# Gated recurrent block, differential attention and two gated feed-forward layers

A Trainium2 kernel in Tile, and a series of changes to it. Each change is traced through the code, then its result is given.

The kernel keeps the residual stream of 288 tokens in SBUF as 16 chunks and runs every projection except the recurrent gates' as a list of units, each a weight slab of up to eight 128-column blocks. For each unit `nc.sync` loads the slab, `cut_hi` on the scalar engine and `cut_lo` on the vector engine split it into a float32r high and low part, and the tensor engine does three matmuls per block into a PSUM bank. A `Stream` object holds the follow-up stages of each finished tile under a due step, and `S.run_due(i)` writes them into the program between the units in due order, while `S.force` pulls them forward when a unit needs their result. The pools `wpool`, `com`, `rgp`, `pacc`, `psS` and `psA` rotate slots by tag, and a slot passes on when every access to the old tile has finished. The semaphores are generated from the recorded reads and writes.

## The inputs

The reference program's inputs, by name, type and shape:

~~~text
x_prompt: float32 [1, 256, 2048]
x_sample: float32 [1, 32, 2048]
state_rglru_conv: float32 [1, 1, 3, 2048]
state_rglru_h: float32 [1, 1, 2048]
cache_attn_k: float32 [1, 1, 256, 16, 128]
cache_attn_v: float32 [1, 1, 256, 8, 256]
state_ffn_conv: float32 [2, 1, 2, 11264]
rg_norm: float32 [1, 2048]
rg_w_in: float32 [1, 2048, 4096]
rg_conv_w: float32 [1, 4, 2048]
rg_conv_b: float32 [1, 2048]
rg_gate_w: float32 [1, 16, 128, 256]
rg_gate_b: float32 [1, 16, 256]
rg_log_lambda: float32 [1, 2048]
rg_w_out: float32 [1, 2048, 2048]
at_norm: float32 [1, 2048]
at_w_qkv: float32 [1, 2048, 6144]
at_lambda: float32 [1, 4, 128]
at_subln: float32 [1, 256]
at_w_out: float32 [1, 2048, 2048]
ffn_norm: float32 [2, 2048]
ffn_w_up: float32 [2, 2048, 11264]
ffn_conv_w: float32 [2, 3, 11264]
ffn_conv_b: float32 [2, 11264]
ffn_w_down: float32 [2, 5632, 2048]
final_norm: float32 [2048]
~~~

## The kernel

This version passes the check below.

~~~python
import math
from contextlib import ExitStack
import numpy as np
import concourse.bacc as bacc
import concourse.bass as bass
import concourse.tile as tile
from concourse import bass_utils, mybir
from concourse.masks import make_identity
F32 = mybir.dt.float32
F32R = mybir.dt.float32r
I32 = mybir.dt.int32
AF = mybir.ActivationFunctionType
OP = mybir.AluOpType
AX = mybir.AxisListType
P = 128
D = 2048
NS, NP = 32, 256
T = NS + NP
KC = D // P
DFF = 5632
NF = DFF // P
HALF = NF // 2
NH = 8
EPS = 1e-6
NEG = -1e30
FIRST = 6
LAM0 = 0.8 - 0.6 * math.exp(-0.3 * 1)
SCALE = 128.0 ** -0.5
REC_W = 296
REC_N = 292
REC_P = 36
UP_W = 292
UP_N = 290
UP_P = 34
RG_COLS = {}
FF_COLS = {}
def _cols(table, parts):
    off = 0
    for name, n in parts:
        table[name] = (off, n)
        off += n
    return off
N_RG = _cols(RG_COLS, [("norm", KC), ("cw", 4 * KC), ("cb", KC), ("gb", 2 * KC), ("ll", KC),
                       ("h0", KC), ("hist", 3 * KC), ("an", KC), ("sub", 2), ("fin", KC)])
N_FF = _cols(FF_COLS, [("n0", KC), ("n1", KC)]
             + [(f"{k}{l}", n * 2 * NF) for l in range(2) for k, n in (("w", 3), ("b", 1), ("h", 2))])
class Stream:
    def __init__(self):
        self.units = []
        self.pending = []
        self.done = set()
        self.seq = 0
    def at(self, due, fn):
        self.pending.append((due, self.seq, fn))
        self.seq += 1
    def chain(self, base, *stages):
        if stages:
            lag, fn = stages[0]
            def run():
                fn()
                self.chain(base, *stages[1:])
            self.at(base + lag, run)
    def run_due(self, now):
        while True:
            ready = [e for e in self.pending if e[0] <= now]
            if not ready:
                return
            e = min(ready, key=lambda a: (a[0], a[1]))
            self.pending.remove(e)
            e[2]()
    def force(self, keys):
        while any(k not in self.done for k in keys):
            e = min(self.pending, key=lambda a: (a[0], a[1]))
            self.pending.remove(e)
            e[2]()
def trunk(ctx, tc, d, prefetch=5, ahead=3):
    nc = tc.nc
    S = Stream()
    const = ctx.enter_context(tc.tile_pool(name="const", bufs=1))
    main = ctx.enter_context(tc.tile_pool(name="main", bufs=1))
    wpool = ctx.enter_context(tc.tile_pool(name="wpool", bufs=4))
    com = ctx.enter_context(tc.tile_pool(name="com", bufs=2))
    pacc = ctx.enter_context(tc.tile_pool(name="pacc", bufs=4, space=bass.MemoryType.PSUM))
    psS = ctx.enter_context(tc.tile_pool(name="psS", bufs=1, space=bass.MemoryType.PSUM))
    psA = ctx.enter_context(tc.tile_pool(name="psA", bufs=2, space=bass.MemoryType.PSUM))
    xx = [main.tile([P, 2 * T], F32, tag=f"x{c}", name=f"x{c}") for c in range(KC // 2)]
    x = [xx[c // 2][:, (c % 2) * T:(c % 2 + 1) * T] for c in range(KC)]
    xh = [main.tile([P, T], F32R, tag=f"xh{c}", name=f"xh{c}") for c in range(KC)]
    xl = [main.tile([P, T], F32R, tag=f"xl{c}", name=f"xl{c}") for c in range(KC)]
    Hh = [main.tile([P, T], F32R, tag=f"Hh{c}", name=f"Hh{c}") for c in range(KC)]
    Hl = [main.tile([P, T], F32R, tag=f"Hl{c}", name=f"Hl{c}") for c in range(KC)]
    crg = const.tile([P, N_RG], F32, tag="crg", name="crg")
    cff = const.tile([P, N_FF], F32, tag="cff", name="cff")
    ones = const.tile([P, P], F32, tag="ones", name="ones")
    ident = const.tile([P, P], F32, tag="ident", name="ident")
    lam = const.tile([P, 4], F32, tag="lam", name="lam")
    spc = const.tile([P, 5, KC], F32, tag="spc", name="spc")
    subc = const.tile([P, 2], F32, tag="subc", name="subc")
    st_conv = const.tile([P, KC, 2, 3], F32, tag="st_conv", name="st_conv")
    st_h = const.tile([P, KC, 2], F32, tag="st_h", name="st_h")
    st_ff = const.tile([P, 2 * NF, 2, 2], F32, tag="st_ff", name="st_ff")
    def rg(name, i, n=1):
        o = RG_COLS[name][0] + i
        return crg[:, o:o + n]
    def ff(name, i, n=1):
        o = FF_COLS[name][0] + i
        return cff[:, o:o + n]
    def r32(t):
        return t.bitcast(F32)
    def split(hi, lo, src):
        nc.scalar.activation(hi, src, AF.Copy)
        nc.vector.tensor_sub(lo, src, r32(hi))
    def norm_hi(c, gcol):
        nc.scalar.activation(xh[c], x[c], AF.Copy, scale=gcol)
    def norm_lo(c, gcol, key):
        nc.vector.scalar_tensor_tensor(xl[c], x[c], gcol, r32(xh[c]), op0=OP.mult, op1=OP.subtract)
        S.done.add((key, c))
    acc_box = {}
    def norm_sq(c, odd=False):
        sq = com.tile([P, T], F32, tag="sq", name="sq", bufs=4)
        nc.scalar.activation(sq, x[c], AF.Square)
        if c == 0:
            acc_box["a"] = com.tile([P, T], F32, tag="ssq", name="ssq", bufs=1)
            nc.gpsimd.tensor_copy(acc_box["a"], sq)
        elif odd:
            if c == 1:
                acc_box["b"] = rgp.tile([P, T], F32, tag="t", name="ssq1", bufs=4)
                nc.vector.tensor_copy(acc_box["b"], sq)
            else:
                nc.vector.tensor_add(acc_box["b"], acc_box["b"], sq)
        elif c == KC - 1:
            acc_box["b"] = sq
        else:
            nc.gpsimd.tensor_add(acc_box["a"], acc_box["a"], sq)
    def rsqrt_steps(total, n, tag):
        v = com.tile([P, T], F32, tag="nv", name="nv", bufs=1)
        z = com.tile([P, T], F32, tag="nz", name="nz", bufs=1)
        y = com.tile([P, T], F32, tag=tag, name=tag, bufs=1)
        def guess():
            nc.vector.tensor_scalar(v, total, 1.0 / n, EPS, op0=OP.mult, op1=OP.add)
            nc.vector.tensor_scalar(y.bitcast(I32), v.bitcast(I32), -0.5, float(0x5F3759DF),
                                    op0=OP.mult, op1=OP.add)
        def cubic():
            nc.vector.tensor_mul(z, y, y)
            nc.vector.tensor_mul(z, z, v)
            nc.vector.scalar_tensor_tensor(z, z, -10.0 / 3.0, z, op0=OP.add, op1=OP.mult)
            nc.vector.scalar_tensor_tensor(y, z, 5.0, y, op0=OP.add, op1=OP.mult)
        def newton():
            nc.vector.tensor_mul(z, y, y)
            nc.vector.scalar_tensor_tensor(z, z, -0.5 * (3.0 / 8.0) ** 3, v, op0=OP.mult, op1=OP.mult)
            nc.vector.scalar_tensor_tensor(y, z, 1.5 * 3.0 / 8.0, y, op0=OP.add, op1=OP.mult)
        return y, guess, cubic, newton
    rb_box = {}
    def norm_row(key):
        ps = psA.tile([P, 512], F32, tag="A", name="ssq_ps")
        nc.tensor.matmul(ps[:, :T], ones, acc_box["a"], start=True, stop=False)
        nc.tensor.matmul(ps[:, :T], ones, acc_box["b"], start=False, stop=True)
        rb_box["r"], *steps = rsqrt_steps(ps[:, :T], D, "rb")
        for f in steps:
            f()
        S.done.add((key, "r"))
    def evac_scaled(dst, ps, key):
        S.force([(key, "r")])
        nc.vector.tensor_mul(dst, ps, rb_box["r"][:, :ps.shape[-1]])
    def tile_units(src, m, k0, cuts, hi, lo, need, done, bank=None):
        st = {"ps": None, "bank": bank}
        out = []
        n = sum(cuts)
        a = 0
        for w in cuts:
            ks = list(range(a, a + w))
            out.append(dict(src=src[m, :, (k0 + a) * P:(k0 + a + w) * P], ks=ks, hi=hi, lo=lo, st=st,
                            first=a == 0, last=a + w == n, need=[need(k) for k in ks], done=done,
                            pre=None))
            a += w
        return out
    def phase(tiles, group):
        out = []
        head, rest = tiles[:group], tiles[group:]
        for i in range(max(len(t) for t in head)):
            for t in head:
                if i < len(t):
                    out.append(t[i])
        for t in rest:
            out += t
        S.units += out
        return out
    def residual_done(m, gcol, key, final, late=0):
        def done(i, ps):
            def s1():
                nc.vector.tensor_add(x[m], x[m], ps[:, :T])
                if final is None:
                    return
                if final:
                    norm_sq(m)
                    nc.scalar.activation(x[m], x[m], AF.Copy, scale=gcol)
                    S.done.add((key, m))
                    return
                if late == 0:
                    s2()
                else:
                    S.at(i + 1 + late, s2)
            def s2():
                norm_hi(m, gcol)
                norm_sq(m)
                S.at(i + 2 + late, lambda: norm_lo(m, gcol, key))
            S.at(i + 1, s1)
            if final is not None and m == KC - 1:
                S.at(i + 3, lambda: norm_row(key))
        return done
    rgp_cm = tc.tile_pool(name="rgp", bufs=2)
    rgp = rgp_cm.__enter__()
    pools = {"rg": (rgp_cm, rgp)}
    recbuf = [rgp.tile([P, REC_W], F32, tag=f"rec{i}", name=f"rec{i}", bufs=1) for i in range(2)]
    lamb = rgp.tile([P, 4, P], F32, tag="lamb", name="lamb", bufs=1)
    rgs = {}
    gws = {}
    def gate_weights_load(n):
        raw = rgp.tile([P, 256], F32, tag="gwr", name="gwr", bufs=3)
        nc.sync.dma_start(raw, d["w_gate"][n])
        gws[n] = raw
    def gate_weights_split(n):
        hi = rgp.tile([P, 256], F32R, tag="gwh", name="gwh")
        lo = rgp.tile([P, 256], F32R, tag="gwl", name="gwl")
        split(hi, lo, gws[n])
        gws[n] = (hi, lo)
    def rec_done(n):
        def done(i, ps):
            buf = recbuf[n % 2]
            e = rgs[n] = {}
            k = n % 2
            def s1():
                gate_weights_load(n)
                nc.gpsimd.tensor_copy(buf[:, 0:3], rg("hist", 3 * n, 3))
                S.force([("n0", "r")])
                rb = rb_box["r"]
                nc.vector.tensor_mul(buf[:, 3:35], ps[:, 0:NS], rb[:, 0:NS])
                nc.vector.tensor_mul(buf[:, 39:295], ps[:, NS:T], rb[:, NS:T])
                e["xc"] = rgp.tile([P, REC_N], F32, tag="xc", name="xc", bufs=5)
                nc.scalar.activation(e["xc"], buf[:, 0:REC_N], AF.Identity,
                                     scale=rg("cw", n), bias=rg("cb", n))
                nc.gpsimd.tensor_copy(st_conv[:, n, 0, :], buf[:, 292:295])
                nc.gpsimd.tensor_copy(st_conv[:, n, 1, :], buf[:, 32:35])
            def s2():
                for t in range(1, 4):
                    nc.vector.scalar_tensor_tensor(e["xc"], buf[:, t:t + REC_N], rg("cw", t * KC + n),
                                                   e["xc"], op0=OP.mult, op1=OP.add)
            def s3():
                e["h"] = rgp.tile([P, REC_N], F32R, tag="xch", name="xch")
                nc.scalar.activation(e["h"], e["xc"], AF.Copy)
                gate_weights_split(n)
            def s4():
                e["l"] = rgp.tile([P, REC_N], F32R, tag="xcl", name="xcl")
                nc.vector.tensor_sub(e["l"], e["xc"], r32(e["h"]))
            def s6():
                if k == 0:
                    gp = psS.tile([P, 2, 512], F32, tag="S", name="gate_ps")
                    e["gp"] = [gp[:, j, :REC_N] for j in range(2)]
                else:
                    e["gp"] = [psA.tile([P, 512], F32, tag="A", name="gate_ps")[:, :REC_N] for j in range(2)]
                wh, wl = gws[n]
                for j in range(2):
                    c0 = j * P
                    o = e["gp"][j]
                    nc.tensor.matmul(o, wh[:, c0:c0 + P], e["h"], start=True, stop=False)
                    nc.tensor.matmul(o, wh[:, c0:c0 + P], e["l"], start=False, stop=False)
                    nc.tensor.matmul(o, wl[:, c0:c0 + P], e["h"], start=False, stop=True)
            def s7():
                gp = e["gp"]
                r = rgp.tile([P, REC_N], F32, tag="r", name="r", bufs=2)
                e["i"] = rgp.tile([P, REC_N], F32, tag="ip", name="ip", bufs=4)
                nc.scalar.activation(r, gp[0], AF.Sigmoid, bias=rg("gb", 2 * n))
                nc.scalar.activation(e["i"], gp[1], AF.Sigmoid, bias=rg("gb", 2 * n + 1))
                e["t"] = rgp.tile([P, REC_N], F32, tag="t", name="t", bufs=4)
                nc.scalar.activation(e["t"], r, AF.Tanh, scale=spc[:, 0, n:n + 1])
                e["q"] = rgp.tile([P, REC_N], F32, tag="q", name="q", bufs=2)
                nc.scalar.activation(e["q"], e["t"], AF.Copy, bias=1.0)
                nc.gpsimd.tensor_mul(e["i"], e["i"], e["xc"])
            def s8():
                nc.vector.reciprocal(e["q"], e["q"])
                nc.gpsimd.tensor_mul(e["i"], e["i"], e["q"])
            def s9():
                e["a"] = rgp.tile([P, REC_N], F32, tag="a", name="a", bufs=4)
                nc.scalar.activation(e["a"], e["q"], AF.Copy, scale=2.0, bias=-1.0)
            w = (1, 2, 3, 3, 4, 2)[n] if n < 6 else 0
            v = w if n > 1 else 0
            stages = [(1, s1), (2, s2), (3 + v, s3), (4 + v, s4)]
            stages += [(t + w, f) for t, f in ((6, s6), (7, s7), (8, s8), (9, s9))]
            if k == 1:
                def s10():
                    for q in (n - 1, n):
                        u = rgs[q]
                        nc.scalar.activation(u["t"], u["t"], AF.Sqrt, scale=4.0)
                        nc.gpsimd.tensor_mul(u["i"], u["i"], u["t"])
                def s11(q):
                    def f():
                        u = rgs[q]
                        u["hs"] = rgp.tile([P, T], F32, tag="hs", name="hs", bufs=4)
                        nc.vector.tensor_tensor_scan(u["hs"][:, 0:NS], u["a"][:, 0:NS], u["i"][:, 0:NS],
                                                     rg("h0", q), op0=OP.mult, op1=OP.add)
                        nc.vector.tensor_tensor_scan(u["hs"][:, NS:T], u["a"][:, REC_P:REC_N],
                                                     u["i"][:, REC_P:REC_N], 0.0,
                                                     op0=OP.mult, op1=OP.add)
                        nc.gpsimd.tensor_copy(st_h[:, q, :], u["hs"][:, NS - 1:T:NP])
                        S.done.add(("hs", q))
                    return f
                stages += [(10 + w, s10), (11 + w, s11(n - 1)), (12 + w, s11(n))]
            S.chain((21, 22, 23, 25, 25, 29)[n] if n < 6 else i, *stages)
        return done
    def gate_done(n):
        def done(i, ps):
            e = {}
            k = n % 2
            def s1():
                e["y"] = rgp.tile([P, T], F32, tag="y", name="y", bufs=5)
                evac_scaled(e["y"], ps[:, :T], "n0")
            def s2():
                nc.scalar.activation(e["y"], e["y"], AF.Gelu_apprx_tanh)
            def s3():
                nc.gpsimd.tensor_mul(e["y"], e["y"], rgs[n]["hs"])
            def s4():
                nc.scalar.activation(Hh[n], e["y"], AF.Copy)
            def s5():
                nc.vector.tensor_sub(Hl[n], e["y"], r32(Hh[n]))
                S.done.add(("H0", n))
            w = 0 if k else 2
            S.at(i + 1, s1)
            S.at(i + 2 + w, s2)
            due = [i + 3 + w]
            def poll():
                if ("hs", n) in S.done:
                    s3()
                    S.chain(due[0], (1, s4), (2, s5))
                else:
                    due[0] += 1
                    S.at(due[0], poll)
            S.at(due[0], poll)
        return done
    ffx = {}
    def up_done(l, half, j, branch, pair):
        def done(i, ps):
            f = branch * NF + half * HALF + j
            key = f"n{2 * l + 1}"
            def s1():
                buf = pair.setdefault(("buf", branch), ffx["buf"][ffx["n"] % 3])
                ffx["n"] += 1
                nc.gpsimd.tensor_copy(buf[:, 0:2], ff(f"h{l}", 2 * f, 2))
                S.force([(key, "r")])
                rb = rb_box["r"]
                nc.vector.tensor_mul(buf[:, 2:34], ps[:, 0:NS], rb[:, 0:NS])
                nc.vector.tensor_mul(buf[:, 36:292], ps[:, NS:T], rb[:, NS:T])
                c = pair[branch] = ffx["pool"].tile([P, UP_N], F32, tag=f"c{branch}", name="c")
                nc.scalar.activation(c, buf[:, 0:UP_N], AF.Identity,
                                     scale=ff(f"w{l}", f), bias=ff(f"b{l}", f))
                nc.gpsimd.tensor_copy(st_ff[:, f, 0, :], buf[:, 290:292])
                nc.gpsimd.tensor_copy(st_ff[:, f, 1, :], buf[:, 32:34])
            def s2():
                c, buf = pair[branch], pair[("buf", branch)]
                for t in range(1, 3):
                    nc.vector.scalar_tensor_tensor(c, buf[:, t:t + UP_N], ff(f"w{l}", t * 2 * NF + f), c,
                                                   op0=OP.mult, op1=OP.add)
            def s3():
                nc.scalar.activation(pair[0], pair[0], AF.Gelu_apprx_tanh)
            def s3b():
                h = pair["h"] = ffx["pool"].tile([P, T], F32, tag="h", name="h")
                g, u = pair[0], pair[1]
                nc.vector.tensor_mul(h[:, 0:NS], g[:, 0:NS], u[:, 0:NS])
                nc.vector.tensor_mul(h[:, NS:T], g[:, UP_P:UP_N], u[:, UP_P:UP_N])
                nc.scalar.activation(ffx["h"][j], h, AF.Copy)
            def s4():
                nc.vector.tensor_sub(ffx["l"][j], pair["h"], r32(ffx["h"][j]))
                S.done.add((("up", l, half), j))
            if branch == 0:
                S.chain(i, (1, s1), (2, s2), (3, s3))
            else:
                S.chain(i, (1, s1), (2, s2), (3, s3b), (4, s4))
        return done
    at = {}
    def head_cache_load(h):
        p = at["pool"]
        kr = p.tile([P, 2, NP], F32, tag="kr", name="kr", bufs=1)
        vr = p.tile([P, 2, NP], F32, tag="vr", name="vr", bufs=1)
        nc.sync.dma_start(kr, d["cache_k"][h])
        nc.sync.dma_start(vr, d["cache_v"][h])
        at[("cr", h)] = (kr, vr)
    def head_cache_split(h, nm):
        p = at["pool"]
        if nm == "v":
            cv = at[("cv", h)] = p.tile([P, 2, 2, NP], F32R, tag="cv", name="cv", bufs=1)
            split(cv[:, :, 0, :], cv[:, :, 1, :], at[("cr", h)][1])
            return
        hi = p.tile([P, 2, T], F32R, tag="ckh", name="ch", bufs=1)
        lo = p.tile([P, 2, T], F32R, tag="ckl", name="cl", bufs=1)
        split(hi[:, :, 0:NP], lo[:, :, 0:NP], at[("cr", h)][0])
        at[("ck", h)] = (hi, lo)
    def qk_done(h, which, j):
        def done(i, ps):
            e = {}
            def s1():
                if which == "q" and j == 0:
                    head_cache_load(h)
                p = at["pool"]
                e["f"] = p.tile([P, T], F32, tag="qkf", name="qkf", bufs=3)
                evac_scaled(e["f"], ps[:, :T], "n2")
                e["h"] = p.tile([P, T], F32R, tag=f"{which}h{j}", name="qkh", bufs=1)
                nc.scalar.activation(e["h"], e["f"], AF.Copy)
            def s2():
                p = at["pool"]
                e["l"] = p.tile([P, T], F32R, tag=f"{which}l{j}", name="qkl", bufs=1)
                nc.vector.tensor_sub(e["l"], e["f"], r32(e["h"]))
                at[(which, h, j)] = (e["h"], e["l"])
                if which == "k":
                    ckh, ckl = at[("ck", h)]
                    nc.scalar.activation(ckh[:, j, NP:T], e["f"][:, 0:NS], AF.Copy)
                    nc.vector.tensor_sub(ckl[:, j, NP:T], e["f"][:, 0:NS], r32(ckh)[:, j, NP:T])
                if which == "q" and j == 1:
                    head_cache_split(h, "k")
            S.chain(i, (1, s1), (2, s2))
            if which == "k":
                S.at(i + 3, lambda: nc.sync.dma_start(d["o_k"][2 * h + j], e["f"]))
                if j == 1:
                    lags = (5, 6, 8, 11, 12) if h < NH - 1 else (4, 5, 6, 8, 9)
                    S.chain(i, *[(t, lambda f=f: f(h)) for t, f in
                                 zip(lags, (scores, softmax, combine, probs_t, probs_lo))])
                    S.at(i + 3, lambda: head_cache_split(h, "v"))
        return done
    def mm3(o, a, b, start=True, stop=True):
        (ah, al), (bh, bl) = a, b
        nc.tensor.matmul(o, ah, bh, start=start, stop=False)
        nc.tensor.matmul(o, ah, bl, start=False, stop=False)
        nc.tensor.matmul(o, al, bh, start=False, stop=stop)
    def cut(pair, *sl):
        return tuple(t[sl] for t in pair)
    def scores(h):
        al = slice(None)
        sp = psS.tile([P, 2, 512], F32, tag="S", name="sc_ps")
        at[("sp", h)] = sp
        at[("ss", h)] = []
        for j in range(2):
            q, k = at[("q", h, j)], at[("k", h, j)]
            mm3(sp[:, j, 0:128], cut(q, al, slice(32, 160)), cut(k, al, slice(32, 160)))
            mm3(sp[:, j, 128:384], cut(q, al, slice(160, 288)), cut(k, al, slice(32, 288)))
            ss = psA.tile([P, 512], F32, tag="A", name="ss_ps")
            ck = cut(at[("ck", h)], al, j)
            mm3(ss[:, 0:T], cut(q, al, slice(0, 128)), ck)
            at[("ss", h)].append(ss)
        nc.vector.memset(sp[0:64, :, 64:128], NEG)
        nc.vector.memset(sp[0:64, :, 320:384], NEG)
    def softmax(h):
        p = at["pool"]
        sp, ss = at[("sp", h)], at[("ss", h)]
        mx = p.tile([P, 6], F32, tag="mx", name="mx")
        sm = p.tile([P, 6], F32, tag="sm", name="sm")
        mxs = p.tile([P, 2], F32, tag="mxs", name="mxs")
        sms = p.tile([P, 2], F32, tag="sms", name="sms")
        nc.vector.tensor_reduce(mx[:, 0:2], sp[:, :, 0:128], axis=AX.X, op=OP.max)
        nc.vector.tensor_reduce(mx[:, 2:4], sp[:, :, 128:384], axis=AX.X, op=OP.max)
        nc.vector.tensor_scalar(mx[:, 0:4], mx[:, 0:4], -SCALE, None, op0=OP.mult)
        for j in range(2):
            nc.vector.tensor_reduce(mxs[0:NS, j:j + 1], ss[j][0:NS, 0:T], axis=AX.X, op=OP.max)
        nc.vector.tensor_scalar(mxs[0:NS], mxs[0:NS], -SCALE, None, op0=OP.mult)
        pp = p.tile([P, 2, 384], F32, tag="pp", name="pp", bufs=1)
        pps = at["pps"]
        for b, (lo, hi) in enumerate(((0, 128), (128, 384))):
            for j in range(2):
                c = 2 * b + j
                nc.scalar.activation(pp[:, j, lo:hi], sp[:, j, lo:hi], AF.Exp, scale=SCALE,
                                     bias=mx[:, c:c + 1], accum_out=sm[:, c:c + 1])
        for j in range(2):
            nc.scalar.activation(pps[0:NS, j, 0:T], ss[j][0:NS, 0:T], AF.Exp, scale=SCALE,
                                 bias=mxs[0:NS, j:j + 1], accum_out=sms[0:NS, j:j + 1])
        at[("p", h)] = (pp, pps, sm, sms)
    def combine(h):
        pp, pps, sm, sms = at[("p", h)]
        nc.vector.reciprocal(sm[:, 0:4], sm[:, 0:4])
        nc.vector.reciprocal(sms[0:NS], sms[0:NS])
        for c in (1, 3):
            nc.vector.tensor_scalar(sm[:, c:c + 1], sm[:, c:c + 1], lam[:, 3:4], None, op0=OP.mult)
        nc.vector.tensor_scalar(sms[0:NS, 1:2], sms[0:NS, 1:2], lam[0:NS, 3:4], None, op0=OP.mult)
        for b, (lo, hi) in enumerate(((0, 128), (128, 384))):
            nc.vector.tensor_scalar(pp[:, 0, lo:hi], pp[:, 0, lo:hi], sm[:, 2 * b:2 * b + 1], None,
                                    op0=OP.mult)
            nc.vector.scalar_tensor_tensor(pp[:, 0, lo:hi], pp[:, 1, lo:hi], sm[:, 2 * b + 1:2 * b + 2],
                                           pp[:, 0, lo:hi], op0=OP.mult, op1=OP.add)
        nc.vector.tensor_scalar(pps[0:NS, 0, 0:T], pps[0:NS, 0, 0:T], sms[0:NS, 0:1], None, op0=OP.mult)
        nc.vector.scalar_tensor_tensor(pps[0:NS, 0, 0:T], pps[0:NS, 1, 0:T], sms[0:NS, 1:2],
                                       pps[0:NS, 0, 0:T], op0=OP.mult, op1=OP.add)
    def probs_t(h):
        p = at["pool"]
        pp, pps = at[("p", h)][:2]
        tp = psA.tile([P, 512], F32, tag="A", name="pt_ps")
        ts = psA.tile([P, 512], F32, tag="A", name="pts_ps")
        for t, src in ((ts, pps), (tp, pp)):
            for b in range(3):
                nc.tensor.transpose(t[:, 128 * b:128 * b + 128], src[:, 0, 128 * b:128 * b + 128], ident)
        hi = p.tile([P, 384], F32R, tag="pth", name="pth", bufs=1)
        lo = p.tile([P, 384], F32R, tag="ptl", name="ptl", bufs=1)
        sm = at["pts"]
        three = ts[:, 0:384].rearrange("p (b t) -> p b t", b=3)[:, :, 0:NS]
        nc.scalar.activation(sm[:, 1:4, 1, :], three, AF.Copy)
        nc.scalar.activation(hi, tp[:, 0:384], AF.Copy)
        at[("pt", h)] = (hi, lo, sm, three, tp)
    def probs_lo(h):
        hi, lo, sm, three, tp = at[("pt", h)]
        nc.vector.tensor_sub(lo, tp[:, 0:384], r32(hi))
        nc.vector.tensor_sub(sm[:, 1:4, 0, :], three, r32(sm)[:, 1:4, 1, :])
        S.done.add(("pt", h))
    def v_done(h, e_):
        def done(i, ps):
            def s1():
                f = at["pool"].tile([P, T], F32, tag="vf", name="vf")
                evac_scaled(f, ps[:, :T], "n2")
                at[("vf", h, e_)] = f
            def s2():
                p = at["pool"]
                tp = psS.tile([P, 2, 512], F32, tag="S", name="vt_ps")
                for z in range(2):
                    f = at[("vf", h, z)]
                    nc.tensor.transpose(tp[:, 0, 128 * z:128 * z + 128], f[:, 32:160], ident)
                    nc.tensor.transpose(tp[:, 0, 256 + 128 * z:384 + 128 * z], f[:, 160:288], ident)
                    nc.tensor.transpose(tp[:, 1, 128 * z:128 * z + 128], f[:, 0:128], ident)
                vh, vl = (p.tile([P, 512], F32R, tag="vp" + z, name="vp", bufs=1) for z in "hl")
                vs = at["vs"]
                nc.scalar.activation(vh, tp[:, 0, :], AF.Copy)
                nc.scalar.activation(vs[0:NS, 0:256], tp[0:NS, 1, 0:256], AF.Copy)
                nc.vector.tensor_sub(vl, tp[:, 0, :], r32(vh))
                nc.vector.tensor_sub(vs[0:NS, 256:512], tp[0:NS, 1, 0:256], r32(vs)[0:NS, 0:256])
                at[("v", h)] = (vh, vl)
            S.at(i + 1, s1)
            S.at(i + 3, lambda: nc.sync.dma_start(d["o_v"][2 * h + e_], at[("vf", h, e_)]))
            if e_ == 1:
                lags = (4, 9, 11) if h < NH - 1 else (2, 6, 7)
                S.chain(i, (lags[0], s2), (lags[1], lambda: av(h)), (lags[2], lambda: subln(h, i + lags[2])))
        return done
    def av(h):
        S.force([("pt", h)])
        p = at["pool"]
        pt = at[("pt", h)][:2]
        sm = at[("pt", h)][2]
        cv = at[("cv", h)]
        al = slice(None)
        at[("o", h)] = []
        sqs = []
        if h < NH - 1:
            sp = psS.tile([P, 2, 512], F32, tag="S", name="os_ps")[:, 0, :]
        else:
            sp = psA.tile([P, 512], F32, tag="A", name="os_ps")
        for b in range(3):
            w = sm[:, b:b + 2].rearrange("p b z t -> p (b z t)")
            m = at["vs"] if b == 2 else cv[:, b].rearrange("p z e -> p (z e)")
            nc.tensor.matmul(sp, w, m, start=b == 0, stop=b == 2)
        half = at["osh"]
        nc.scalar.activation(half[64:P], sp[64:P, 256:512], AF.Copy)
        nc.vector.tensor_add(half[64:P], half[64:P], sp[64:P, 0:256])
        os_ps = []
        for e_ in range(2):
            o = psA.tile([P, 512], F32, tag="A", name="o_ps")
            v0 = cut(at[("v", h)], al, slice(128 * e_, 128 * e_ + 128))
            v1 = cut(at[("v", h)], al, slice(256 + 128 * e_, 384 + 128 * e_))
            mm3(o[:, 128:384], v0, cut(pt, al, slice(0, 256)), stop=False)
            mm3(o[:, 256:384], v1, cut(pt, al, slice(256, 384)), start=False)
            os_ps.append(o)
        for e_ in range(2):
            o = os_ps[e_]
            nc.tensor.transpose(o[:, 0:P], half[:, 128 * e_:128 * e_ + 128], ident)
            os_ = p.tile([P, T], F32, tag="os", name="os")
            nc.scalar.activation(os_, o[:, 96:384], AF.Copy)
            nc.vector.tensor_add(os_[:, 0:NS], os_[:, 0:NS], o[:, 64:96])
            at[("o", h)].append(os_)
        for e_ in range(2):
            sq = p.tile([P, T], F32, tag="osq", name="osq")
            nc.scalar.activation(sq, at[("o", h)][e_], AF.Square)
            sqs.append(sq)
        nc.gpsimd.tensor_add(sqs[0], sqs[0], sqs[1])
        at[("osq", h)] = sqs[0]
    def subln(h, now):
        ps = psA.tile([P, 512], F32, tag="A", name="osq_ps")
        nc.tensor.matmul(ps[:, :T], ones, at[("osq", h)], start=True, stop=True)
        r, *steps = rsqrt_steps(ps[:, :T], 256, "ro")
        def out():
            for e_ in range(2):
                nc.vector.scalar_tensor_tensor(at[("o", h)][e_], at[("o", h)][e_], subc[:, e_:e_ + 1], r,
                                               op0=OP.mult, op1=OP.mult)
                nc.scalar.activation(Hh[2 * h + e_], at[("o", h)][e_], AF.Copy)
        def out_lo():
            for e_ in range(2):
                c = 2 * h + e_
                nc.vector.tensor_sub(Hl[c], at[("o", h)][e_], r32(Hh[c]))
                S.done.add(("H1", c))
        steps += [out, out_lo]
        steps[0]()
        lags = (1, 2, 4, 5) if h < NH - 1 else (1, 2, 3, 4)
        S.chain(now, *zip(lags, steps[1:]))
    def need_of(key):
        return lambda k: (key, k)
    order = [("r", 0), ("r", 1), ("g", 0), ("g", 1), ("r", 2), ("r", 3)]
    for n in range(4, KC, 2):
        order += [("r", n), ("r", n + 1), ("g", n - 2), ("g", n - 1)]
    order += [("g", KC - 2), ("g", KC - 1)]
    tiles = [tile_units(d["w_in"], n + (KC if w == "r" else 0), 0, [8, 8] if t >= FIRST else [2, 2, 4, 8],
                        xh, xl, need_of("n0"), rec_done(n) if w == "r" else gate_done(n),
                        t - 4 if t in (4, 5) else None)
             for t, (w, n) in enumerate(order)]
    phase(tiles, FIRST)
    def open_pool(name, old):
        def f():
            if old:
                cm = pools.pop(old)[0]
                cm.__exit__(None, None, None)
            cm = tc.tile_pool(name=name, bufs=2)
            pools[name] = (cm, cm.__enter__())
        return f
    phase([tile_units(d["w_rg_out"], m, 0, [8, 8], Hh, Hl, need_of("H0"),
                      residual_done(m, ff("n0", m), "n1", False)) for m in range(KC)], 4)
    def ffn(l, nkey_next, gnext, final, old):
        name = f"ffn{l}"
        def begin():
            open_pool(name, old)()
            p = pools[name][1]
            ffx["pool"] = p
            ffx["n"] = 0
            ffx["h"] = Hh + [p.tile([P, T], F32R, tag=f"Hh{c}", name="Hhx", bufs=1) for c in range(KC, HALF)]
            ffx["l"] = Hl + [p.tile([P, T], F32R, tag=f"Hl{c}", name="Hlx", bufs=1) for c in range(KC, HALF)]
            ffx["buf"] = [p.tile([P, UP_W], F32, tag=f"up{c}", name=f"up{c}", bufs=1) for c in range(3)]
            for b in ffx["buf"]:
                nc.gpsimd.memset(b[:, 34:36], 0.0)
        for half in range(2):
            tiles = []
            for j in range(HALF):
                pair = {}
                for br in range(2):
                    m = br * NF + half * HALF + j
                    tiles.append(tile_units(d[f"w_up{l}"], m, 0, [8, 8], xh, xl, need_of(f"n{2 * l + 1}"),
                                            up_done(l, half, j, br, pair)))
            us = phase(tiles, 4 if half == 0 else 1)
            if half == 0:
                us[0]["pre"] = begin
            hi, lo = LazyList(ffx, "h"), LazyList(ffx, "l")
            phase([tile_units(d[f"w_dn{l}"], m, half * HALF, [8, 7, 7], hi, lo, need_of(("up", l, half)),
                              residual_done(m, gnext(m), nkey_next, None if half == 0 else final))
                   for m in range(KC)], 4)
    class LazyList:
        def __init__(self, box, key):
            self.box, self.key = box, key
        def __getitem__(self, i):
            return self.box[self.key][i]
    ffn(0, "n2", lambda m: rg("an", m), False, "rg")
    def attn_begin():
        nc.scalar.dma_start(d["o_ffn0"], st_ff.rearrange("p f s r -> p (f s r)"))
        open_pool("attn", "ffn0")()
        at["pool"] = pools["attn"][1]
        for name, shape, dt, part in (("pts", [P, 4, 2, NS], F32R, lambda t: r32(t)[:, 0]),
                                      ("vs", [P, 512], F32R, r32),
                                      ("pps", [P, 2, 384], F32, lambda t: t),
                                      ("osh", [P, 256], F32, lambda t: t)):
            at[name] = at["pool"].tile(shape, dt, tag=name, name=name, bufs=1)
            nc.gpsimd.memset(part(at[name]), 0.0)
    tiles = []
    for h in range(NH):
        for w, base in (("q", 0), ("k", KC)):
            for j in range(2):
                tiles.append(tile_units(d["w_qkv"], base + 2 * h + j, 0, [8, 8], xh, xl, need_of("n2"),
                                        qk_done(h, w, j)))
        for e_ in range(2):
            tiles.append(tile_units(d["w_qkv"], 2 * KC + 2 * h + e_, 0, [8, 8], xh, xl, need_of("n2"),
                                    v_done(h, e_)))
    ua = phase(tiles, 4)
    ua[0]["pre"] = attn_begin
    phase([tile_units(d["w_at_out"], m, 0, [8, 4, 4] if m < 6 else [4, 4, 8] if m < 8 else [8, 8],
                      Hh, Hl, need_of("H1"),
                      residual_done(m, ff("n1", m), "n3", False, 5 + m if m < 6 else 0),
                      m - 4 if m in (4, 5) else None)
           for m in range(KC)], 6)
    ffn(1, "n4", lambda m: rg("fin", m), True, "attn")
    S.at(len(S.units) - 3 * KC + 8,
         lambda: nc.sync.dma_start(d["o_ffn1"], st_ff.rearrange("p f s r -> p (f s r)")))
    units = S.units
    def load(u, raw=None):
        n = len(u["ks"]) * P
        u["raw"] = raw or wpool.tile([P, 1024], F32, tag="wr", name="wr", bufs=4)
        nc.sync.dma_start(u["raw"][:, :n], u["src"])
    def cut_hi(u):
        n = len(u["ks"]) * P
        u["wh"] = wpool.tile([P, 1024], F32R, tag="wh", name="wh")
        nc.scalar.activation(u["wh"][:, :n], u["raw"][:, :n], AF.Copy)
    def cut_lo(u):
        n = len(u["ks"]) * P
        u["wl"] = wpool.tile([P, 1024], F32R, tag="wl", name="wl")
        nc.vector.tensor_sub(u["wl"][:, :n], u["raw"][:, :n], r32(u["wh"])[:, :n])
    def cutw(u):
        cut_hi(u)
        cut_lo(u)
    nc.vector.memset(ones, 1.0)
    for b in recbuf:
        nc.gpsimd.memset(b, 0.0)
    def load_x(*pairs):
        for c in pairs:
            nc.sync.dma_start(xx[c], d["x"][c])
    def split_x(a, b):
        for c in range(a, b):
            norm_hi(c, rg("norm", c))
            norm_lo(c, rg("norm", c), "n0")
    def square_x(a, b):
        for c in range(a, b):
            norm_sq(c, odd=c % 2 == 1)
    def coef():
        l = rg("ll", 0, KC)
        o, e, s, s2, q = (spc[:, i, :] for i in range(5))
        nc.scalar.activation(e, l, AF.Abs)
        nc.scalar.activation(e, e, AF.Exp, scale=-1.0)
        nc.gpsimd.tensor_scalar(s, e, 2.0, None, op0=OP.add)
        nc.vector.reciprocal(s, s)
        nc.gpsimd.tensor_mul(s, s, e)
        nc.gpsimd.tensor_mul(s2, s, s)
        nc.gpsimd.memset(q, 1.0 / 17)
        for k in range(7, -1, -1):
            nc.gpsimd.tensor_mul(q, q, s2)
            nc.gpsimd.tensor_scalar(q, q, 1.0 / (2 * k + 1), None, op0=OP.add)
        nc.gpsimd.tensor_mul(q, q, s)
        nc.gpsimd.tensor_scalar(q, q, 8.0, None, op0=OP.mult)
        nc.gpsimd.tensor_scalar(o, l, -4.0, 0.0, op0=OP.mult, op1=OP.max)
        nc.gpsimd.tensor_add(o, o, q)
    nc.sync.dma_start(crg[:, 0:KC], d["p_rg"][:, 0:KC])
    for i in range(16):
        raw = None
        if i < 2 * FIRST:
            tag, n = (("hs", T), ("y", T), ("a", REC_N))[i // 4]
            raw = rgp.tile([P, n], F32, tag=tag, name="w0", bufs=5 if tag == "y" else 4)
        load(units[i], raw)
        if i == 0:
            load_x(0)
        elif i == FIRST - 1:
            load_x(1)
            nc.sync.dma_start(crg[:, KC:], d["p_rg"][:, KC:])
        elif i == 2 * FIRST - 1:
            load_x(2, 3)
    load_x(4, 5, 6, 7)
    make_identity(nc, ident)
    cutw(units[0])
    split_x(0, 2)
    for u in units[1:4]:
        cutw(u)
    S.at(8, coef)
    def side_loads():
        nc.sync.dma_start(cff, d["p_ff"])
        nc.sync.dma_start(lamb, d["p_lam"].partition_broadcast(P))
    def lam_setup():
        pr = lamb[:, 0:4:2, :]
        nc.vector.tensor_mul(pr, lamb[:, 0:4:2, :], lamb[:, 1:4:2, :])
        nc.vector.tensor_reduce(lam[:, 0:2], pr, axis=AX.X, op=OP.add)
        nc.scalar.activation(lam[:, 0:2], lam[:, 0:2], AF.Exp)
        nc.vector.tensor_sub(lam[:, 2:3], lam[:, 1:2], lam[:, 0:1])
        nc.vector.tensor_scalar(lam[:, 3:4], lam[:, 2:3], -LAM0, None, op0=OP.add)
        nc.vector.tensor_scalar(subc, rg("sub", 0, 2), 1.0 - LAM0, None, op0=OP.mult)
    for t, c, n in ((3, 2, 2), (9, 4, 2), (10, 6, 2), (14, 8, 4), (16, 12, 4)):
        S.at(t, lambda c=c, n=n: split_x(c, c + n))
    for t, c, n in ((17, 0, 4), (18, 4, 4), (19, 8, 4), (20, 12, 4)):
        S.at(t, lambda c=c, n=n: square_x(c, c + n))
    S.at(21, lambda: norm_row("n0"))
    S.at(28, side_loads)
    S.at(44, lam_setup)
    def rg_states():
        nc.scalar.dma_start(d["o_conv"], st_conv.rearrange("p c s r -> p (c s r)"))
        nc.scalar.dma_start(d["o_h"], st_h.rearrange("p c s -> p (c s)"))
    S.at(2 * 2 * KC + 2 * FIRST + 14, rg_states)
    spare = {}
    dma_ptr, cut_ptr = 16, 4
    for i, u in enumerate(units):
        while dma_ptr < len(units) and dma_ptr <= i + prefetch:
            load(units[dma_ptr])
            dma_ptr += 1
        cuts = units[cut_ptr:i + ahead + 1]
        cut_ptr += len(cuts)
        for c in cuts:
            cut_hi(c)
        S.run_due(i)
        for c in cuts:
            cut_lo(c)
        if u["pre"]:
            u["pre"]()
        S.force(u["need"])
        if u["first"]:
            bank = u["st"]["bank"]
            if bank is None:
                u["st"]["ps"] = pacc.tile([P, 512], F32, tag="acc", name="acc")
            else:
                if bank == 0:
                    spare["ps"] = psS.tile([P, 2, 512], F32, tag="S", name="spare")
                u["st"]["ps"] = spare["ps"][:, bank, :]
        ps = u["st"]["ps"]
        nk = len(u["ks"])
        for z, k in enumerate(u["ks"]):
            o = ps[:, :T]
            wh, wl = u["wh"][:, z * P:(z + 1) * P], u["wl"][:, z * P:(z + 1) * P]
            h, lo = u["hi"][k], u["lo"][k]
            nc.tensor.matmul(o, wh, h, start=u["first"] and z == 0, stop=False)
            nc.tensor.matmul(o, wh, lo, start=False, stop=False)
            nc.tensor.matmul(o, wl, h, start=False, stop=u["last"] and z == nk - 1)
        if u["last"]:
            u["done"](i, ps)
    S.run_due(10 ** 9)
    rb = rb_box["r"]
    for c in range(KC):
        eng = nc.gpsimd if c in (1, 4, 7, 10, 13) else nc.vector
        eng.tensor_mul(x[c], x[c], rb)
        if c < 2:
            nc.sync.dma_start(d["y"][0][:, c * T:(c + 1) * T], x[c])
        elif c % 2:
            nc.sync.dma_start(d["y"][c // 2], xx[c // 2])
    for cm, _ in list(pools.values())[::-1]:
        cm.__exit__(None, None, None)
def build(arrays, outs):
    nc = bacc.Bacc("TRN2", target_bir_lowering=False, num_devices=1)
    d = {}
    for k, a in arrays.items():
        d[k] = nc.dram_tensor(k, a.shape, mybir.dt.from_np(a.dtype), kind="ExternalInput").ap()
    for k, s in outs.items():
        d[k] = nc.dram_tensor(k, s, F32, kind="ExternalOutput").ap()
    with tile.TileContext(nc) as tc, ExitStack() as ctx:
        with tc.manual_schedule():
            trunk(ctx, tc, d)
    nc.finalize()
    return nc
def vec(a):
    a = a.reshape(-1, a.shape[-1] // P, P)
    return a.transpose(2, 0, 1).reshape(P, -1)
def rows(a):
    a = a.reshape(a.shape[0], -1, P)
    return a.transpose(2, 1, 0).reshape(P, -1)
def weight(a):
    k, m = a.shape
    return np.ascontiguousarray(
        a.reshape(k // P, P, m // P, P).transpose(2, 1, 0, 3)).reshape(m // P, P, k)
def kernel(x_prompt, x_sample, state_rglru_conv, state_rglru_h, cache_attn_k, cache_attn_v,
           state_ffn_conv, rg_norm, rg_w_in, rg_conv_w, rg_conv_b, rg_gate_w, rg_gate_b,
           rg_log_lambda, rg_w_out, at_norm, at_w_qkv, at_lambda, at_subln, at_w_out,
           ffn_norm, ffn_w_up, ffn_conv_w, ffn_conv_b, ffn_w_down, final_norm):
    g = {k: np.asarray(v) for k, v in locals().items()}
    a = {}
    xt = np.concatenate([g["x_sample"][0], g["x_prompt"][0]], axis=0)
    a["x"] = np.ascontiguousarray(xt.T.reshape(KC // 2, 2, P, T).transpose(0, 2, 1, 3)).reshape(KC // 2, P, 2 * T)
    a["p_rg"] = np.ascontiguousarray(np.concatenate([
        vec(g["rg_norm"]), vec(g["rg_conv_w"][0]), vec(g["rg_conv_b"]),
        rows(g["rg_gate_b"][0].reshape(KC, 2, P).transpose(1, 0, 2).reshape(2, D)),
        vec(g["rg_log_lambda"]), vec(g["state_rglru_h"][0]), rows(g["state_rglru_conv"][0, 0]),
        vec(g["at_norm"]), vec(g["at_subln"]), vec(g["final_norm"][None])], axis=1))
    parts = [vec(g["ffn_norm"][0:1]), vec(g["ffn_norm"][1:2])]
    for l in range(2):
        parts += [vec(g["ffn_conv_w"][l]), vec(g["ffn_conv_b"][l:l + 1]), rows(g["state_ffn_conv"][l, 0])]
    a["p_ff"] = np.ascontiguousarray(np.concatenate(parts, axis=1))
    a["p_lam"] = np.ascontiguousarray(g["at_lambda"][0])
    a["w_gate"] = np.ascontiguousarray(g["rg_gate_w"][0])
    a["w_in"] = weight(g["rg_w_in"][0])
    a["w_rg_out"] = weight(g["rg_w_out"][0])
    a["w_qkv"] = weight(g["at_w_qkv"][0])
    a["w_at_out"] = weight(g["at_w_out"][0])
    for l in range(2):
        a[f"w_up{l}"] = weight(g["ffn_w_up"][l])
        a[f"w_dn{l}"] = weight(g["ffn_w_down"][l])
    a["cache_k"] = np.ascontiguousarray(
        g["cache_attn_k"][0, 0].reshape(NP, NH, 2, P).transpose(1, 3, 2, 0))
    a["cache_v"] = np.ascontiguousarray(
        g["cache_attn_v"][0, 0].reshape(2, P, NH, 256).transpose(2, 1, 0, 3))
    outs = {"y": (KC // 2, P, 2 * T), "o_conv": (P, KC * 6), "o_h": (P, KC * 2), "o_k": (2 * NH, P, T),
            "o_v": (2 * NH, P, T), "o_ffn0": (P, 8 * NF), "o_ffn1": (P, 8 * NF)}
    nc = build(a, outs)
    res = bass_utils.run_bass_kernel_spmd(nc, [a], core_ids=[0]).results[0]
    r = {k: np.asarray(res[k]) for k in outs}
    y = r["y"].reshape(KC // 2, P, 2, T).transpose(0, 2, 1, 3).reshape(D, T).T
    conv = r["o_conv"].reshape(P, KC, 2, 3).transpose(2, 3, 1, 0).reshape(2, 1, 1, 3, D)
    hst = r["o_h"].reshape(P, KC, 2).transpose(2, 1, 0).reshape(2, 1, 1, D)
    k = r["o_k"].reshape(D, T).T
    v = r["o_v"].reshape(D, T).T
    fc = np.stack([r[f"o_ffn{l}"].reshape(P, 2 * NF, 2, 2).transpose(2, 3, 1, 0).reshape(2, 2, 2 * DFF)
                   for l in range(2)])
    c = np.ascontiguousarray
    return (c(y[NS:][None]), c(y[:NS][None]),
            c(conv[0]), c(hst[1]), c(k[NS:].reshape(1, 1, NP, 2 * NH, P)),
            c(v[NS:].reshape(1, 1, NP, NH, 256)), c(fc[:, 0][:, None]),
            c(conv[1]), c(hst[0]), c(k[:NS].reshape(1, 1, NS, 2 * NH, P)),
            c(v[:NS].reshape(1, 1, NS, NH, 256)), c(fc[:, 1][:, None]))
~~~

## The check

Each version is built for the chip and then run in the instruction-level simulator with its race detector on. The run must end, and the outputs must be finite and agree with the reference within bounds. A version can fail by a data race (a PSUM bank conflict among them), a semaphore race, a deadlock, NaN or inf, wrong values, a read of memory that it has not written, or a refusal by the build. The simulator fills memory that was never written with NaN and refuses most reads of bytes that still belong to an earlier tile. Tile gives a tile its slot at its first write; tiles of one tag take their slots in the order in which the code first writes them, while other ready work may be reordered; a deadlock over slots is found when the kernel is built.

## Change 1, to the kernel above

~~~diff
--- before.py
+++ after.py
@@ -23,7 +23,6 @@
 NH = 8
 EPS = 1e-6
 NEG = -1e30
-FIRST = 6
 LAM0 = 0.8 - 0.6 * math.exp(-0.3 * 1)
 SCALE = 128.0 ** -0.5
 REC_W = 296
@@ -216,7 +215,7 @@
     rgs = {}
     gws = {}
     def gate_weights_load(n):
-        raw = rgp.tile([P, 256], F32, tag="gwr", name="gwr", bufs=3)
+        raw = rgp.tile([P, 256], F32, tag="gwr", name="gwr")
         nc.sync.dma_start(raw, d["w_gate"][n])
         gws[n] = raw
     def gate_weights_split(n):
@@ -236,7 +235,7 @@
                 rb = rb_box["r"]
                 nc.vector.tensor_mul(buf[:, 3:35], ps[:, 0:NS], rb[:, 0:NS])
                 nc.vector.tensor_mul(buf[:, 39:295], ps[:, NS:T], rb[:, NS:T])
-                e["xc"] = rgp.tile([P, REC_N], F32, tag="xc", name="xc", bufs=5)
+                e["xc"] = rgp.tile([P, REC_N], F32, tag="xc", name="xc", bufs=4)
                 nc.scalar.activation(e["xc"], buf[:, 0:REC_N], AF.Identity,
                                      scale=rg("cw", n), bias=rg("cb", n))
                 nc.gpsimd.tensor_copy(st_conv[:, n, 0, :], buf[:, 292:295])
@@ -282,9 +281,8 @@
             def s9():
                 e["a"] = rgp.tile([P, REC_N], F32, tag="a", name="a", bufs=4)
                 nc.scalar.activation(e["a"], e["q"], AF.Copy, scale=2.0, bias=-1.0)
-            w = (1, 2, 3, 3, 4, 2)[n] if n < 6 else 0
-            v = w if n > 1 else 0
-            stages = [(1, s1), (2, s2), (3 + v, s3), (4 + v, s4)]
+            w = (1, 2, 1, 1)[n] if n < 4 else 0
+            stages = [(1, s1), (2, s2), (3, s3), (4, s4)]
             stages += [(t + w, f) for t, f in ((6, s6), (7, s7), (8, s8), (9, s9))]
             if k == 1:
                 def s10():
@@ -305,14 +303,14 @@
                         S.done.add(("hs", q))
                     return f
                 stages += [(10 + w, s10), (11 + w, s11(n - 1)), (12 + w, s11(n))]
-            S.chain((21, 22, 23, 25, 25, 29)[n] if n < 6 else i, *stages)
+            S.chain(i + (1 if n < 2 else 0), *stages)
         return done
     def gate_done(n):
         def done(i, ps):
             e = {}
             k = n % 2
             def s1():
-                e["y"] = rgp.tile([P, T], F32, tag="y", name="y", bufs=5)
+                e["y"] = rgp.tile([P, T], F32, tag="y", name="y", bufs=4)
                 evac_scaled(e["y"], ps[:, :T], "n0")
             def s2():
                 nc.scalar.activation(e["y"], e["y"], AF.Gelu_apprx_tanh)
@@ -597,11 +595,10 @@
     for n in range(4, KC, 2):
         order += [("r", n), ("r", n + 1), ("g", n - 2), ("g", n - 1)]
     order += [("g", KC - 2), ("g", KC - 1)]
-    tiles = [tile_units(d["w_in"], n + (KC if w == "r" else 0), 0, [8, 8] if t >= FIRST else [2, 2, 4, 8],
-                        xh, xl, need_of("n0"), rec_done(n) if w == "r" else gate_done(n),
-                        t - 4 if t in (4, 5) else None)
-             for t, (w, n) in enumerate(order)]
-    phase(tiles, FIRST)
+    tiles = [tile_units(d["w_in"], n + (KC if w == "r" else 0), 0, [8, 8] if n >= 2 else [2, 2, 4, 8],
+                        xh, xl, need_of("n0"), rec_done(n) if w == "r" else gate_done(n))
+             for w, n in order]
+    phase(tiles, 4)
     def open_pool(name, old):
         def f():
             if old:
@@ -693,9 +690,9 @@
     nc.vector.memset(ones, 1.0)
     for b in recbuf:
         nc.gpsimd.memset(b, 0.0)
-    def load_x(*pairs):
-        for c in pairs:
-            nc.sync.dma_start(xx[c], d["x"][c])
+    def load_x(a, b):
+        for c in range(a, b):
+            nc.sync.dma_start(x[c], d["x"][c // 2][:, (c % 2) * T:(c % 2 + 1) * T])
     def split_x(a, b):
         for c in range(a, b):
             norm_hi(c, rg("norm", c))
@@ -720,27 +717,19 @@
         nc.gpsimd.tensor_scalar(q, q, 8.0, None, op0=OP.mult)
         nc.gpsimd.tensor_scalar(o, l, -4.0, 0.0, op0=OP.mult, op1=OP.max)
         nc.gpsimd.tensor_add(o, o, q)
-    nc.sync.dma_start(crg[:, 0:KC], d["p_rg"][:, 0:KC])
-    for i in range(16):
-        raw = None
-        if i < 2 * FIRST:
-            tag, n = (("hs", T), ("y", T), ("a", REC_N))[i // 4]
-            raw = rgp.tile([P, n], F32, tag=tag, name="w0", bufs=5 if tag == "y" else 4)
-        load(units[i], raw)
-        if i == 0:
-            load_x(0)
-        elif i == FIRST - 1:
-            load_x(1)
-            nc.sync.dma_start(crg[:, KC:], d["p_rg"][:, KC:])
-        elif i == 2 * FIRST - 1:
-            load_x(2, 3)
-    load_x(4, 5, 6, 7)
+    nc.sync.dma_start(crg, d["p_rg"])
+    for i in range(12):
+        tag = "hs" if i < 4 else "y"
+        load(units[i], rgp.tile([P, T], F32, tag=tag, name="w0", bufs=4) if i < 8 else None)
+        if i in (0, 4, 8):
+            load_x(i // 2, max(i, 2))
+    load_x(8, KC)
     make_identity(nc, ident)
     cutw(units[0])
     split_x(0, 2)
     for u in units[1:4]:
         cutw(u)
-    S.at(8, coef)
+    coef()
     def side_loads():
         nc.sync.dma_start(cff, d["p_ff"])
         nc.sync.dma_start(lamb, d["p_lam"].partition_broadcast(P))
@@ -752,19 +741,19 @@
         nc.vector.tensor_sub(lam[:, 2:3], lam[:, 1:2], lam[:, 0:1])
         nc.vector.tensor_scalar(lam[:, 3:4], lam[:, 2:3], -LAM0, None, op0=OP.add)
         nc.vector.tensor_scalar(subc, rg("sub", 0, 2), 1.0 - LAM0, None, op0=OP.mult)
-    for t, c, n in ((3, 2, 2), (9, 4, 2), (10, 6, 2), (14, 8, 4), (16, 12, 4)):
+    for t, c, n in ((1, 2, 2), (3, 4, 2), (5, 6, 2), (7, 8, 4), (8, 12, 4)):
         S.at(t, lambda c=c, n=n: split_x(c, c + n))
-    for t, c, n in ((17, 0, 4), (18, 4, 4), (19, 8, 4), (20, 12, 4)):
+    for t, c, n in ((9, 0, 4), (10, 4, 4), (11, 8, 4), (12, 12, 4)):
         S.at(t, lambda c=c, n=n: square_x(c, c + n))
-    S.at(21, lambda: norm_row("n0"))
-    S.at(28, side_loads)
-    S.at(44, lam_setup)
+    S.at(14, lambda: norm_row("n0"))
+    S.at(24, side_loads)
+    S.at(40, lam_setup)
     def rg_states():
         nc.scalar.dma_start(d["o_conv"], st_conv.rearrange("p c s r -> p (c s r)"))
         nc.scalar.dma_start(d["o_h"], st_h.rearrange("p c s -> p (c s)"))
-    S.at(2 * 2 * KC + 2 * FIRST + 14, rg_states)
+    S.at(72 + 14, rg_states)
     spare = {}
-    dma_ptr, cut_ptr = 16, 4
+    dma_ptr, cut_ptr = 12, 4
     for i, u in enumerate(units):
         while dma_ptr < len(units) and dma_ptr <= i + prefetch:
             load(units[dma_ptr])
~~~

The change starts the `w_in` phase with four interleaved tiles instead of six, drops its `spare` banks, cuts `gwr`, `xc` and `y` by one slot, and reschedules the prologue loads and early stages. Two things are to be checked: whether every `gwr`, `xc` and `y` slot's last reader is issued before its next first write, and whether each `pacc` bank is evacuated before a later tile needs it.

The four head tiles fill units 0 to 15, and a later tile t ends at unit 9 + 2t. `gate_weights_load` therefore runs at steps 14, 15, 18, 20, 22, 24 for n = 0 to 5 and then in pairs every eight steps. Each split comes two steps after its load, and loads n - 2 and n are four or more steps apart, so two `gwr` slots suffice. `xc` is written in the same `s1` and last read in `s7`: 0 and 1 end at 21 and 23, and 4 and 5 start at 22 and 24.

`y` first holds units 4 to 7, cut at steps 1 to 4. Gates 0 and 1 finish `s5` at 29 and 30; gates 4 and 5 write at 34 and 36. From gate 2 on, `s5` comes eight or fewer steps after the write, and gate n + 4 writes twelve or more steps after that write.

For `pacc`, tiles 4 to 7 start at units 16, 18, 20, 22, while `s1` evacuates tiles 0 to 3 at steps 14, 15, 15, 16. After that, tile t - 4 is evacuated at step 2 + 2t and tile t starts at 8 + 2t. No first write precedes the reader that it displaces.

Verdict: it passes the check.

Result: the version passed the check.

## Change 2, to the kernel above

~~~diff
--- before.py
+++ after.py
@@ -216,7 +216,7 @@
     rgs = {}
     gws = {}
     def gate_weights_load(n):
-        raw = rgp.tile([P, 256], F32, tag="gwr", name="gwr", bufs=3)
+        raw = rgp.tile([P, 256], F32, tag="gwr", name="gwr")
         nc.sync.dma_start(raw, d["w_gate"][n])
         gws[n] = raw
     def gate_weights_split(n):
~~~

The change drops `bufs=3` from the `gwr` tile in `gate_weights_load`, so the tag takes the two slots that `rgp` gives by default. Two things are to be checked: whether each `gwr` load gets its slot without waiting on a `gate_weights_split` queued behind a `cut_hi` whose weight load follows it on `nc.sync`, and whether each `gwr` tile is split before its slot is rewritten.

Six interleaved tiles fill units 0 to 23. The chain bases put `gate_weights_load` for n = 0 to 4 at steps 22, 23, 24, 26 and 26, and `gate_weights_split` at 24, 25, 29, 31 and 32. Loads 0 and 1 take the two slots. Loads 2 and 3 take them over once splits 0 and 1 have run; those splits stand behind `cut_hi` of units 27 and 28, whose loads were written at steps 22 and 23.

Load 4, at step 26, needs the slot of load 2, which split 2 frees at step 29. Step 29 writes `cut_hi` of unit 32 (`i + ahead`) before `S.run_due(i)`, so on the scalar queue split 2 stands behind that cut. Unit 32 is loaded at step 27 (`i + prefetch`), behind load 4 on `nc.sync`.

Load 4 waits for split 2, split 2 for `cut_hi` of unit 32, that cut for its load, and that load for load 4. As for the second place, a slot passes on only after its tile's reads, so nothing is overwritten; both slots stay held by tiles 2 and 3 and the circle never opens.

Verdict: it deadlocks.

Result: the version deadlocked.

~~~text
DeadlockException: Deadlock detected!
Tile gwr_898 (needed by I-899, InstDMACopy from kernel.py::220) is waiting for a slot of tag 'gwr' (without tag= or offset=, a tile's tag is its name) of pool 'rgp' (bufs=2); all of that tag's slots are held by gwr_797, gwr_887.
If the tiles on a line above must be live at the same time, raise bufs= for their tag or give some of them another tag.
  line 866, in kernel: nc = build(a, outs)
  line 819, in build: with tile.TileContext(nc) as tc, ExitStack() as ctx:
~~~

## Change 3, to the kernel above

~~~diff
--- before.py
+++ after.py
@@ -740,7 +740,7 @@
     split_x(0, 2)
     for u in units[1:4]:
         cutw(u)
-    S.at(8, coef)
+    coef()
     def side_loads():
         nc.sync.dma_start(cff, d["p_ff"])
         nc.sync.dma_start(lamb, d["p_lam"].partition_broadcast(P))
@@ -752,19 +752,19 @@
         nc.vector.tensor_sub(lam[:, 2:3], lam[:, 1:2], lam[:, 0:1])
         nc.vector.tensor_scalar(lam[:, 3:4], lam[:, 2:3], -LAM0, None, op0=OP.add)
         nc.vector.tensor_scalar(subc, rg("sub", 0, 2), 1.0 - LAM0, None, op0=OP.mult)
-    for t, c, n in ((3, 2, 2), (9, 4, 2), (10, 6, 2), (14, 8, 4), (16, 12, 4)):
+    for t, c, n in ((1, 2, 2), (3, 4, 2), (5, 6, 2), (7, 8, 4), (8, 12, 4)):
         S.at(t, lambda c=c, n=n: split_x(c, c + n))
-    for t, c, n in ((17, 0, 4), (18, 4, 4), (19, 8, 4), (20, 12, 4)):
+    for t, c, n in ((9, 0, 4), (10, 4, 4), (11, 8, 4), (12, 12, 4)):
         S.at(t, lambda c=c, n=n: square_x(c, c + n))
-    S.at(21, lambda: norm_row("n0"))
-    S.at(28, side_loads)
-    S.at(44, lam_setup)
+    S.at(14, lambda: norm_row("n0"))
+    S.at(24, side_loads)
+    S.at(40, lam_setup)
     def rg_states():
         nc.scalar.dma_start(d["o_conv"], st_conv.rearrange("p c s r -> p (c s r)"))
         nc.scalar.dma_start(d["o_h"], st_h.rearrange("p c s -> p (c s)"))
-    S.at(2 * 2 * KC + 2 * FIRST + 14, rg_states)
+    S.at(72 + 14, rg_states)
     spare = {}
-    dma_ptr, cut_ptr = 16, 4
+    dma_ptr, cut_ptr = 12, 4
     for i, u in enumerate(units):
         while dma_ptr < len(units) and dma_ptr <= i + prefetch:
             load(units[dma_ptr])
~~~

The change calls `coef` at once, moves `split_x`, `square_x`, `norm_row`, `side_loads`, `lam_setup` and `rg_states` to earlier steps, and starts `dma_ptr` at 12 while the prologue still loads sixteen units. Two things are to be checked: whether loading units 12 to 15 again leaves the `wr` slots free and each cut with its unit's weights, and whether `rg_states` follows the last writes of `st_conv` and `st_h`.

The prologue loads units 0 to 11 into `hs`, `y` and `a` tiles and units 12 to 15 into the four `wr` slots. With `dma_ptr` at 12 and `prefetch=5`, the loop loads units 12 to 15 again at steps 7 to 10. `load` rebinds `u["raw"]`, so the first four `wr` tiles have no reader and each frees its slot when its own DMA ends. `units[cut_ptr:i + ahead + 1]` reaches units 12 to 15 at steps 9 to 12, two steps after each second load, and reads the same weights from the new tile. Unit 16, loaded at step 11, takes the slot of unit 12, cut at step 9.

`coef` reads `crg` columns whose DMA stands above it. `norm_row` at 14 follows the last `square_x` at 12, and `lam_setup` at 40 follows `side_loads` at 24.

Channel block 15 finishes at unit 67. Its `s1` writes `st_conv` at step 68, and `s11(n)` writes `st_h` at 67 + 12 = 79. `72 + 14` is 86, and `S.force` also takes events by due step, so both state DMAs are written after their sources and wait for them.

Verdict: it passes the check.

Result: the version passed the check.

## Change 4, on top of change 1

~~~diff
--- before.py
+++ after.py
@@ -480,9 +480,9 @@
                                     op0=OP.mult)
             nc.vector.scalar_tensor_tensor(pp[:, 0, lo:hi], pp[:, 1, lo:hi], sm[:, 2 * b + 1:2 * b + 2],
                                            pp[:, 0, lo:hi], op0=OP.mult, op1=OP.add)
-        nc.vector.tensor_scalar(pps[0:NS, 0, 0:T], pps[0:NS, 0, 0:T], sms[0:NS, 0:1], None, op0=OP.mult)
-        nc.vector.scalar_tensor_tensor(pps[0:NS, 0, 0:T], pps[0:NS, 1, 0:T], sms[0:NS, 1:2],
-                                       pps[0:NS, 0, 0:T], op0=OP.mult, op1=OP.add)
+        nc.vector.tensor_scalar(pps[0:NS, 0, :], pps[0:NS, 0, :], sms[0:NS, 0:1], None, op0=OP.mult)
+        nc.vector.scalar_tensor_tensor(pps[0:NS, 0, :], pps[0:NS, 1, :], sms[0:NS, 1:2],
+                                       pps[0:NS, 0, :], op0=OP.mult, op1=OP.add)
     def probs_t(h):
         p = at["pool"]
         pp, pps = at[("p", h)][:2]
~~~

The change widens the two `pps` operations in `combine` from the first `T` columns to all 384 columns of the first `NS` rows. Two things are to be checked: whether columns `T` to 383 of both `pps` planes are written before `combine` reads them, and whether those columns of plane 0 hold zero for every head when `probs_t` transposes them.

`attn_begin` allocates `("pps", [P, 2, 384], F32, lambda t: t)` with `bufs=1` and runs `nc.gpsimd.memset(part(at[name]), 0.0)` over it. That covers 128 partitions, both planes and all 384 columns. It is the `pre` of the first attention unit, so it precedes every `softmax` and `combine`. The same tile serves all eight heads. `softmax` writes only `pps[0:NS, j, 0:T]`, columns 0 to 287, so the 96 columns from 288 on are written memory in both planes.

In `combine`, plane 0 of those columns is multiplied by `sms[0:NS, 0:1]`, then plane 1 times `sms[0:NS, 1:2]` is added. Each `sms` value starts as a sum of exponentials with the row maximum subtracted, so it is about 1 or more. Its reciprocal is finite, and so is the product with `lam[0:NS, 3:4]`. Zero times a finite number plus zero is zero, so plane 0 keeps its zeros, and plane 1 is only read there.

No head leaves a remainder for the next one. `probs_t` transposes zeros from those columns for every head, and columns 0 to 287 receive the same arithmetic as in the version it starts from.

Verdict: it passes the check.

Result: the version passed the check.
